# A change to a kernel

A Trainium2 kernel in Tile. Each change is traced through the code before it is run; then its result is given, and at the end why.

## The inputs

From the reference program:

~~~python
D_MODEL = 1024
BATCH = 1
SEQ = 256
DEPTH = 1
CHUNK = 64
Q_BLOCK = 128
MLA_HEADS = 8
Q_LORA = 384
KV_LORA = 256
NOPE_DIM = 64
ROPE_DIM = 32
V_DIM = 64
ROPE_THETA = 10000.0
POOL_WIDTH = 512
POOL_WINDOWS = (2, 4, 8, 16)
N_POOL_GROUPS = len(POOL_WINDOWS)
POOL_GROUP_DIM = POOL_WIDTH // N_POOL_GROUPS
MEM_LEN = 256
MEM_HEADS = 4
MEM_HEAD_DIM = D_MODEL // MEM_HEADS
N_GROUPS = 4
EXPERTS_PER_GROUP = 8
N_EXPERTS = N_GROUPS * EXPERTS_PER_GROUP
EXPERT_FF = 256
TOP_K = 2
EPS = 1e-6
IN_SPLITS = tuple(int(v) for v in np.cumsum([Q_LORA, KV_LORA, ROPE_DIM, POOL_WIDTH, D_MODEL]))
IN_COLS = Q_LORA + KV_LORA + ROPE_DIM + POOL_WIDTH + 2 * D_MODEL
DEPTH_2 = 2
GRID_W = 64
HEAD_DIM = 64
A_Q_HEADS = 8
A_KV_HEADS = 2
A_GROUP = A_Q_HEADS // A_KV_HEADS
B_HEADS = 4
B_V_DIM = 2 * HEAD_DIM
A_WIDTH = A_Q_HEADS * HEAD_DIM
B_WIDTH = B_HEADS * B_V_DIM
A_Q_COLS = A_Q_HEADS * HEAD_DIM
A_KV_COLS = A_KV_HEADS * HEAD_DIM
B_QK_COLS = 2 * B_HEADS * HEAD_DIM
N_BRANCH = 2
def setup_inputs(seed=0):
    out = dict(first_inputs(seed))
    for name, value in second_inputs(seed + 1).items():
        if name != "x":
            out[name + "_2"] = value
    return out
def setup_inputs(seed=0):
    import zlib
    import numpy as np
    out = dict(_drawn_inputs(seed))
    spreads = {}
    factors = {'mix_norm_g': 4.214,
     'q_norm_g': 8.0,
     'kv_norm_g': 7.362,
     'xattn_norm_g': 8.0,
     'mem_norm_g': 7.152,
     'b_router_group': 8.0,
     'b_router_expert': 4.045,
     'final_norm_g': 3.037,
     'ada_b_2': 4.83,
     'norm_g_2': 7.346,
     'qk_g_2': 8.0,
     'lam_p_2': 3.19,
     'subln_g_2': 38.707,
     'b_gate_2': 51.074,
     'final_g_2': 8.304}
    for name, (base, spread) in spreads.items():
        noise = np.random.default_rng([zlib.crc32(name.encode()), seed]).standard_normal(out[name].shape)
        drawn = base * np.exp(spread * noise) if base else spread * noise
        out[name] = __import__('jax').numpy.asarray(drawn.astype(out[name].dtype))
    for name, factor in factors.items():
        out[name] = (out[name] * factor).astype(out[name].dtype)
    return out
~~~

## The kernel

This version passes the check below. Parts that the changes do not touch are left out, as marked.

~~~python
import math
from contextlib import ExitStack
import numpy as np
import concourse.bass as bass
import concourse.tile as tile
from concourse import mybir
from concourse.bass import ds
F32 = mybir.dt.float32
F32R = mybir.dt.float32r
I32 = mybir.dt.int32
AF = mybir.ActivationFunctionType
ALU = mybir.AluOpType
AX = mybir.AxisListType
PSUM = bass.MemoryType.PSUM
P = 128
D = 1024
S = 256
NT = 2
KD = D // P
EPS = 1e-6
NEG = -1.0e30
FF = 2816
FB = 256
NFB = FF // FB
DEPTH2 = 2
CAP = 32
MIX_S4 = 9
MOE_URG = 300
MOE_R0 = 2
MOE_WX = 3
MOE_SP = 2
MOE_T = 0
MOE_WP = 2
# ... lines 34 to 40 stand in the diff
N_RAW = 4
N_HI = 8
LAG = 2
def _constants():
    c = {}
    p = np.arange(P)
    c["ident"] = np.eye(P, dtype=np.float32)
    c["ones"] = np.ones((P, P), np.float32)
    tri = (p[:, None] < p[None, :]).astype(np.float32)
    iota = np.broadcast_to(np.arange(CAP, dtype=np.float32), (P, CAP))
    down = np.broadcast_to(np.arange(8, 0, -1, dtype=np.float32), (P, 8))
    blk = np.zeros((P, NGRP, 32), np.float32)
    for j in range(NGRP):
        blk[p, j, EPG * j + p // CAP] = 1.0
    c["moe"] = np.concatenate([tri, iota, blk.reshape(P, -1), down], axis=1)
    mq = np.zeros((2, S), np.float32)
    mk = np.zeros((2, S), np.float32)
# ... lines 58 to 64 left out
    for g, w in enumerate((2, 4, 8, 16)):
# ... lines 66 to 89 left out
def _kp(w):
    k, n = w.shape
    return w.reshape(k // P, P, n).transpose(1, 0, 2).reshape(P, -1)
# ... lines 93 to 123 left out
COL_OFF, NCOL = _offsets([(n, _COLW[n]) for n, _ in _COLS])
ROW_OFF, NROW = _offsets([(n, w) for n, w, _ in _ROWS])
ROW_W = {n: w for n, w, _ in _ROWS}
class Piece:
    __slots__ = ("key", "kind", "n", "src", "off", "raw", "hi", "lo", "tag", "t_load", "t_hi", "place")
    def __init__(self, key, kind, n, src):
        self.key, self.kind, self.n, self.src = key, kind, n, src
        self.off = self.raw = self.hi = self.lo = self.tag = None
        self.t_load = self.t_hi = -LAG
    def half(self, i):
        if self.tag is None and len(self.place[0]) == 2:
            return self.place[0][i]
        raw = self.place[0][0] if self.tag is None else self.raw
        return raw[:, i * 512:(i + 1) * 512]
class Stream:
    def __init__(self, K, order):
        self.K = K
        self.rec = order is None
        self.order = [] if order is None else order
        self.pos = self.i_dma = self.i_hi = self.i_lo = self.clock = 0
        self.live = {"raw": 0, "hi": 0, "lo": 0}
        self.cap = {"raw": N_RAW, "hi": N_HI, "lo": N_HI}
        self.hold = math.inf
        self.extra = []
        self.deferred = []
        self.ada_done = {}
    def _load(self, p, tag):
        K = self.K
        p.tag, p.t_load = tag, self.clock
        if tag is None:
            p.place = self.extra.pop(0)
            n = PIECE // len(p.place[0])
            for i, x in enumerate(p.place[0]):
                K.nc.sync.dma_start(x, K.piece_ap(p)[:, i * n:(i + 1) * n])
        else:
            self.live[tag] += 1
            p.raw = K.wpool.tile([P, PIECE], F32, name="w", tag=tag, bufs=self.cap[tag])
            K.nc.sync.dma_start(p.raw[:, : p.n], K.piece_ap(p))
    @staticmethod
    def _halves(p):
        return [slice(c, min(c + 512, p.n)) for c in range(0, p.n, 512)]
    def _hi(self, p):
        K = self.K
        self.live["hi"] += 1
        p.t_hi = self.clock
        p.hi = K.wpool.tile([P, PIECE], F32R, name="whi", tag="hi", bufs=N_HI)
        for sl in self._halves(p):
            K.nc.scalar.activation(p.hi[:, sl], p.raw[:, sl], AF.Copy)
    def _lo(self, p):
        K = self.K
        self.live["lo"] += 1
        p.lo = K.wpool.tile([P, PIECE], F32R, name="wlo", tag="lo", bufs=N_HI)
        for sl in self._halves(p):
            K.nc.vector.tensor_sub(p.lo[:, sl], p.raw[:, sl], p.hi[:, sl].bitcast(F32))
        self.live[p.tag] -= 1
        p.raw = None
    def pump(self, upto=-1, raw=N_RAW):
        if self.rec:
            return
        order, live, cap = self.order, self.live, dict(self.cap, raw=raw)
        moved = True
        while moved:
            moved = False
            while self.i_lo < self.i_hi:
                p = order[self.i_lo]
                must = self.i_lo <= upto
                if self.i_lo >= self.hold and p.kind != "R" and not must:
                    break
                if p.kind == "S":
                    if live["lo"] >= cap["lo"] or not must and self.clock - p.t_hi < LAG:
                        break
                    self._lo(p)
                elif p.kind == "A":
                    if not must and self.clock - p.t_load < LAG:
                        break
                    self._ada(p)
                self.i_lo += 1
                moved = True
            while self.i_hi < self.i_dma:
                p = order[self.i_hi]
                if p.kind == "S":
                    if self.i_hi >= self.hold and self.i_hi > upto:
                        break
                    if live["hi"] >= cap["hi"] or live["lo"] >= cap["lo"] or self.i_hi > upto and self.clock - p.t_load < LAG:
                        break
                    self._hi(p)
                self.i_hi += 1
                moved = True
            while self.i_dma < len(order):
# ... lines 213 to 219 stand in the diff
                moved = True
    def hold_after(self, n):
        if not self.rec:
            at = [i for i, p in enumerate(self.order) if i >= self.pos and p.kind == "S"]
            self.hold = at[n] if n < len(at) else math.inf
    def _run_deferred(self, force=None):
        keep = []
        for due, name, fn in self.deferred:
            if due <= self.clock or name == force:
                fn()
            else:
                keep.append((due, name, fn))
        self.deferred = keep
    def get(self, key, kind, n, src):
        self.clock += 1
        if self.rec:
            p = Piece(key, kind, n, src)
            self.order.append(p)
            self._load(p, "raw")
            if kind == "S":
                self._hi(p)
                self._lo(p)
            return p
        while self.order[self.pos].kind == "A":
            self.pump(self.pos)
            self.pos += 1
        p = self.order[self.pos]
        assert p.key == key, (p.key, key)
        self.pump(self.pos)
        self._run_deferred()
        assert p.kind == "R" or p.lo is not None
        self.pos += 1
        return p
    def done(self, *ps):
        for p in ps:
            if p.kind == "S":
                self.live["hi"] -= 1
                self.live["lo"] -= 1
            elif p.tag is not None:
                self.live[p.tag] -= 1
            elif p.place[1]:
                self.extra.append(p.place)
            p.raw = p.hi = p.lo = None
        self.pump()
    def _ada(self, p):
        _, l, m, i = p.key
        self.K.ada_piece(l, m, i, p.raw)
        self.live[p.tag] -= 1
        p.raw = None
        if i == KD - 1:
            self.deferred.append((self.clock + 2, (l, m), lambda: self.K.ada_finish(l, m)))
    def ada_need(self, l, m):
        if (l, m) not in self.ada_done:
            if self.rec:
                self.order.append(Piece(("need", l, m), "N", 0, None))
                for i in range(KD):
                    p = Piece(("ada", l, m, i), "A", PIECE, None)
                    self._load(p, "raw")
                    self._ada(p)
            else:
                at = next((i for i, p in enumerate(self.order) if p.key == ("ada", l, m, KD - 1)))
                if self.i_lo <= at:
                    self.pump(at)
            self._run_deferred((l, m))
        return self.ada_done[(l, m)]
def _ada_src(l, m, i):
    return lambda inp: inp["ada_w_2"][l][i * P:(i + 1) * P, m * D:(m + 1) * D]
def plan(order):
    seq = [p for p in order if p.kind != "N"]
    need = {}
    n = 0
    for p in order:
        if p.kind == "N":
# ... lines 293 to 295 left out
    first = next(i for i, p in enumerate(seq) if p.key[0] == "ffn")
    moe = next(i for i, p in enumerate(seq) if p.kind == "R")
    vecs = sorted(need)
    at = []
    early = vecs[:ADA_EARLY]
    k = 0
    tot = KD * len(early)
    for l, m in early:
        for i in range(KD):
            at.append((8 + (moe - 16 - 8) * (k + 1) / tot, (l, m, i)))
# ... lines 306 to 308 left out
    tot = KD * len(late)
    k = 0
    for l, m in late:
        for i in range(KD):
            at.append((first + 12 + (end - first - 12) * (k + 1) / tot, (l, m, i)))
            k += 1
    cap = len(seq)
    for i in reversed(range(len(at))):
        l, m, q = at[i][1]
        cap = min(cap, need[(l, m)] - 8 - (KD - 1 - q), at[i][0])
        at[i] = (cap, at[i][1])
    out = []
    j = 0
    for i, p in enumerate(seq):
        while j < len(at) and at[j][0] <= i:
            l, m, q = at[j][1]
            out.append(Piece(("ada", l, m, q), "A", PIECE, _ada_src(l, m, q)))
            j += 1
        out.append(Piece(p.key, p.kind, p.n, p.src))
# ... lines 328 to 330 left out
class Kernel:
    def __init__(self, ctx, tc, aps, order, stop=None):
# ... lines 333 to 336 left out
        self.wpool = e(tc.tile_pool(name="wpool", bufs=1))
        self.psum = e(tc.tile_pool(name="psum", bufs=1, space=PSUM))
        self._tags = {}
        self.S = Stream(self, order)
# ... lines 341 to 344 left out
    def piece_ap(self, p):
        if self.S.rec:
            return self.a["w"][0: P * p.n].rearrange("(p n) -> p n", p=P)
        if p.kind == "R":
            return self.a["wm"][p.off][:, : p.n]
        return self.a["w"][p.off: p.off + P * p.n].rearrange("(p n) -> p n", p=P)
    def ct(self, shape, dt=F32, name="c", tag=None, bufs=1):
        return self.cpool.tile(shape, dt, name=name, tag=tag or name, bufs=bufs)
    def ps(self, tag, name="ps"):
        bufs = {"acc": 4, "mm": 2, "tr": 2}[tag]
        return self.psum.tile([P, 512], F32, name=name, tag=tag, bufs=bufs)
    def load(self, dst, src):
        self.tc.keep_in_program_order(self.nc.scalar.dma_start(dst, src))
    def row(self, dst, name, off=0, n=None, pin=True):
        n = ROW_W[name] if n is None else n
# ... lines 360 to 365 left out
    def mm3(self, out, xh, xl, wh, wl, start, stop):
        mm = self.nc.tensor.matmul
        mm(out, lhsT=xh, rhs=wh, start=start, stop=False)
        mm(out, lhsT=xh, rhs=wl, start=False, stop=False)
        mm(out, lhsT=xl, rhs=wh, start=False, stop=stop)
# ... lines 371 to 393 left out
    def ss(self, dst, src, scale=1.0):
        junk = self.ct([P, 512], mybir.dt.bfloat16, name="junk")
# ... lines 396 to 406 left out
    def split_T(self, hi, lo, src, gain=None):
        A, V = self.nc.scalar, self.nc.vector
        if gain is None:
            A.activation(hi, src, AF.Copy)
            V.tensor_sub(lo, src, hi.bitcast(F32))
        else:
            A.activation(hi, src, AF.Identity, scale=gain)
            V.scalar_tensor_tensor(lo, src, gain, hi.bitcast(F32), op0=ALU.mult, op1=ALU.subtract)
    def transpose_split(self, hi, lo, src, kts, t, k0=0):
        for b in range(0, kts, 4):
            n = min(4, kts - b)
            o = self.ps("tr")
# ... lines 419 to 421 left out
            sl = (slice(None), slice(k0 + b, k0 + b + n), slice(t * P, (t + 1) * P))
            self.split_T(hi[sl], lo[sl], ov)
    def defer(self, n, fn):
        self._later.append([n, fn])
    def tick(self):
        due = []
        for x in self._later:
            x[0] -= 1
            if x[0] <= 0:
                due.append(x)
# ... lines 432 to 438 left out
    def dense(self, name, hi, lo, kt, width, src, evac, cb=512, tag="acc", outer=None, mid=None, pre=None, post=None):
# ... lines 440 to 442 left out
        else:
            groups = [([b], b == 0 and mid is not None or b == nb - 1 and post is not None) for b in range(nb)]
        for gi, (blocks, out) in enumerate(groups):
            last = gi == len(groups) - 1
            parts = []
            for b in blocks:
                n = min(cb, width - b * cb)
                per = min(kt, PIECE // n)
                parts += [(b, n, g, min(per, kt - g)) for g in range(0, kt, per)]
            got, outs = {}, {}
            steps = [(t, q) for t in range(NT) for q in parts] if out else [(t, q) for q in parts for t in range(NT)]
            for si, (t, (b, n, g, gn)) in enumerate(steps):
                if (b, g) not in got:
                    sl = (g * P, (g + gn) * P, b * cb, b * cb + n)
                    got[b, g] = self.S.get((name, b, g), "S", gn * n,
                                           lambda inp, sl=sl: _kp(src(inp)[sl[0]:sl[1], sl[2]:sl[3]]))
# ... lines 459 to 462 left out
                for k in range(gn):
                    sk = (slice(None), g + k, slice(t * P, (t + 1) * P))
                    self.mm3(o, hi[sk], lo[sk], p.hi[:, k * n:(k + 1) * n], p.lo[:, k * n:(k + 1) * n],
                             g + k == 0, g + k == kt - 1)
                if last and post is not None and si == len(steps) - 1:
                    post(0)
                if g + gn == kt:
                    evac(t, b, o)
                    if pre is not None:
                        pre(t, b)
                if t == 1:
                    self.S.done(p)
                if gi == 0 and mid is not None and t == 0 and (b, n, g, gn) == parts[-1]:
# ... lines 476 to 480 left out
    def run(self, gen):
        for _ in gen:
# ... lines 483 to 494 left out
    def ada_piece(self, l, m, i, raw):
        V = self.nc.vector
        if i == 0:
            self.ada_acc = self.ct([P, D], name="adaacc", bufs=2)
        acc = self.ada_acc
        c = self.c_act[:, i:i + 1]
        for sl in (slice(0, 512), slice(512, D)):
            if i == 0:
                V.tensor_scalar(acc[:, sl], raw[:, sl], c, None, op0=ALU.mult)
            else:
                V.scalar_tensor_tensor(acc[:, sl], raw[:, sl], c, acc[:, sl], op0=ALU.mult, op1=ALU.add)
        self.ada_accs[(l, m)] = acc
    def ada_finish(self, l, m):
        nc = self.nc
        acc = self.ada_accs.pop((l, m))
        if m % 3 == 2:
            r = self.ct([P, D], name="growt", tag="grow", bufs=3)
            self.row(r, "ada_b", (l * 9 + m) * D, D)
            for h in range(2):
                o = self.ps("tr")
                nc.tensor.matmul(o, lhsT=self.ones, rhs=acc[:, h * 512:(h + 1) * 512], start=True, stop=True)
                nc.vector.tensor_add(r[:, h * 512:(h + 1) * 512], r[:, h * 512:(h + 1) * 512], o)
        else:
            r = self.ct([P, KD], name="acolt", tag="acol", bufs=6)
            o = self.ps("tr")
            for k in range(KD):
                nc.tensor.matmul(o[:, k: k + 1], lhsT=acc[:, k * P:(k + 1) * P], rhs=self.ones[:, 0:1],
                                 start=True, stop=True)
            nc.vector.tensor_add(r, o[:, :KD], self.gcol("ada_b", (l * 9 + m) * 8, 8))
# ... lines 524 to 526 left out
        self.S.ada_done[(l, m)] = r
    def xs_tile(self, dt=F32, name="xs"):
        return self.cpool.tile([P, D], dt, name=name, tag="xs", bufs=2)
    def gain_row(self, name, pin=True):
        r = self.ct([P, D], name="growt", tag="grow", bufs=3)
        self.row(r, name, pin=pin)
        return r
    def build(self):
# ... lines 535 to 537 left out
        self.h = [self.ct([P, D], name=f"h{t}") for t in range(NT)]
        self.cst = self.ct([P, 256], name="cst")
        self.ident, self.ones = self.cst[:, 0:128], self.cst[:, 128:256]
        self.cols = self.ct([P, NCOL], name="cols")
        self.xh = self.ct([P, KD, S], F32R, name="xh")
        self.xl = self.ct([P, KD, S], F32R, name="xl")
        self.ada_accs = {}
        self.c_act = self.ct([P, 8], name="c_act")
# ... lines 546 to 549 left out
        self.S.pump(raw=2)
# ... lines 551 to 553 left out
        self.S.pump()
# ... lines 555 to 559 left out
        for f in (self.mixer, self.cross_moe, self.block2):
            norm = f(norm)
            if self.stop == f.__name__ or norm is None:
                break
        self.flush()
        if norm is not None and not isinstance(norm, NormOut):
# ... lines 566 to 569 left out
    def mixer(self, nrm):
# ... lines 571 to 573 left out
        with self.phase("mix1") as pool:
            def s4(shape, dt=F32, name="s4"):
                return pool.tile(shape, dt, name=name, tag="s4", bufs=12)
            def pt(shape, name="pt"):
                return pool.tile(shape, F32, name=name, tag="pt", bufs=4)
            kvrow = pt([P, 256], "kvrow")
            qrow = pt([P, 384], "qrow")
            self.row(kvrow, "kv_norm_g")
            self.row(qrow, "q_norm_g")
            pos = self.ct([P, 2], I32, name="pos")
            invf = self.ct([P, 16], name="invf")
            self.load(pos, a["pos"])
            self.load(invf, a["invf"])
            cs = self.ct([P, 2, 2, 16], name="cs")
            rs = nrm.rs
            def tables():
                posf = self.small(2)
                V.tensor_copy(posf, pos)
                ang = self.ct([P, 2, 16], name="ang")
                for t in range(NT):
                    V.tensor_scalar(ang[:, t], invf, posf[:, t: t + 1], None, op0=ALU.mult)
                kk = self.ct([P, 2, 16], name="kk")
# ... lines 596 to 615 left out
            kvT = [s4([P, 2, S], F32R, name="kvT") for _ in range(2)]
            qnT = [s4([P, 3, S], F32R, name="qnT") for _ in range(2)]
# ... lines 618 to 633 left out
            self.run(self.dense("w_kv", self.xh, self.xl, 8, 288, lambda i: w_in(i)[:, 384:672], kvz_ev, cb=288,
                                mid=lambda: nrm.post(1)))
            tables()
            self.run(self.dense("w_q", self.xh, self.xl, 8, 384, lambda i: w_in(i)[:, 0:384], qz_ev, cb=384))
            kc = [s4([P, 8, 96], name="kc") for _ in range(2)]
# ... lines 639 to 652 left out
            pw = pt([P, 4, P], "pw")
# ... lines 654 to 658 left out
            for t in range(NT):
                kr = kvz[:, t, 256:288].unsqueeze(1)
                o = self.ct([P, 2, 1, 16], name="ro", bufs=2)
                rope(kr, t, 1, o[:, 0], o[:, 1])
                V.tensor_copy(kc[t][:, :, 64:96], kr.to_broadcast([P, 8, 32]))
            self.run(self.dense("w_u", self.xh, self.xl, 8, 512, lambda i: w_in(i)[:, 672:1184], u_ev))
            self.flush()
            self.run(self.dense("kv_up", kvT[0], kvT[1], 2, 1024, lambda i: i["w_kv_up"][0], kv_ev))
            qc = [s4([P, 8, 96], name="qc") for _ in range(2)]
            def q_ev(t, b, o):
                V.tensor_scalar(qc[t][:, 4 * b:4 * b + 4, :], o.rearrange("p (h c) -> p h c", h=4), rq[t], None, op0=ALU.mult)
                tmp = pt([P, 2, 4, 16])
# ... lines 671 to 673 left out
            for gp in range(2):
                o = self.ps("acc")
# ... lines 676 to 681 left out
            ga = [s4([P, D], name=f"ga{t}") for t in range(NT)]
            gb = [s4([P, D], name=f"gb{t}") for t in range(NT)]
# ... lines 684 to 694 left out
            poolT = [s4([P, 4, S], F32R, name="poolT") for _ in range(2)]
            def pool_y():
                for gp in range(2):
                    o = self.ps("acc")
# ... lines 699 to 705 left out
            self._filler = [
                self.dense("w_gb", self.xh, self.xl, 8, 1024, lambda i: w_in(i)[:, 2208:3232], gate_ev(gb)),
                self.dense("w_pb", poolT[0], poolT[1], 4, 1024, lambda i: i["w_pool_branch"][0], pb_ev),
                self.dense("w_ga", self.xh, self.xl, 8, 1024, lambda i: w_in(i)[:, 1184:2208], gate_ev(ga)),
# ... lines 710 to 714 left out
            def head_T(half):
                for src, m in ((qc, 0), (kc, 1)):
                    x = s4([98, 4, S], name="qkT")
                    qkT.append(x)
# ... lines 719 to 721 left out
                        o = self.ps("tr")
# ... lines 723 to 729 left out
            def scores(hp):
# ... lines 731 to 741 left out
                p0, p1 = pt([P, 2, P], "p0"), pt([P, 2, S], "p1")
# ... lines 743 to 750 left out
            def values(hp, p0, p1, rc):
                pTs = []
                for jj in range(2):
                    o = self.ps("tr")
                    self.tr(o[:, 0:P], p0[:, jj])
                    self.tr(o[:, P:2 * P], p1[:, jj, 0:P])
                    self.tr(o[:, 2 * P:3 * P], p1[:, jj, P:S])
                    pT = pt([P, 3, P], "pT")
                    if jj == 0:
                        V.tensor_copy(pT, o[:, : 3 * P].rearrange("p (j c) -> p j c", j=3))
                    else:
                        A.activation(pT, o[:, : 3 * P].rearrange("p (j c) -> p j c", j=3), AF.Copy)
                    pTs.append(pT)
                self.fill(1)
                ov = self.ps("tr")
                for jj in range(2):
                    hd = 2 * hp + jj
                    pT = pTs[jj]
                    T.matmul(ov[:, jj * 128: jj * 128 + 64], lhsT=pT[:, 0], rhs=vv[:, 0, hd], start=True, stop=True)
                    T.matmul(ov[:, jj * 128 + 64: jj * 128 + 128], lhsT=pT[:, 1], rhs=vv[:, 0, hd], start=True, stop=False)
                    T.matmul(ov[:, jj * 128 + 64: jj * 128 + 128], lhsT=pT[:, 2], rhs=vv[:, 1, hd], start=False, stop=True)
                rv = rc.rearrange("p (t j) -> p j t", t=2).unsqueeze(3).to_broadcast([P, 2, 2, 64])
                V.tensor_tensor(OO[:, :, 2 * hp:2 * hp + 2, :].rearrange("p t j d -> p j t d"),
                                ov[:, :256].rearrange("p (j t d) -> p j t d", j=2, t=2), rv, op=ALU.mult)
# ... lines 775 to 777 left out
            for hp in range(4):
# ... lines 779 to 782 left out
                values(hp, *p)
                self.fill(2)
            OT = [s4([P, 4, S], F32R, name="OT") for _ in range(2)]
# ... lines 786 to 792 left out
            yT = lambda t: self.transpose_split(self.xh, self.xl, ga[t], KD, t)
            self.run(self.dense("w_ab", OT[0], OT[1], 4, 1024, lambda i: i["w_attn_branch"][0], ab_ev, outer=2, post=yT))
            nxt = NormGain(self, "xattn_norm_g")
            self.run(self.dense("w_mo", self.xh, self.xl, 8, 1024, lambda i: i["w_mix_out"][0], self.res_ev(0.5),
# ... lines 797 to 799 left out
    def res_ev(self, f):
        def ev(t, b, o):
            d = self.h[t][:, b * 512:(b + 1) * 512]
            self.nc.vector.scalar_tensor_tensor(d, o, f, d, op0=ALU.mult, op1=ALU.add)
        return ev
# ... lines 805 to 807 left out
    def cross(self, nrm, pool):
        nc, a = self.nc, self.a
        A, V, T = nc.scalar, nc.vector, nc.tensor
        def s8(shape, dt=F32, name="s8"):
            return pool.tile(shape, dt, name=name, tag="s8", bufs=6)
        def pt(shape, name="pt"):
            return pool.tile(shape, F32, name=name, tag="pt", bufs=5)
        mem = s8([P, 2, D], name="mem")
# ... lines 816 to 818 left out
        mT = [s8([P, KD, S], F32R, name="mT") for _ in range(2)]
        mrs = [None, None]
        rs = nrm.rs
        mkT = s8([P, KD, S], name="mkT")
        mv = s8([P, 2, D], name="mv")
        def mem_T(t):
# ... lines 825 to 828 left out
            mrs[t] = self.rstd(st, D)
            self.defer(1, lambda: self.transpose_split(mT[0], mT[1], mem[:, t], KD, t))
        def to_T(dst, src, t, b):
            o = self.ps("tr")
# ... lines 833 to 835 left out
        def T_ev(dst, r, blk):
            def f(t, b, o):
                k = pt([P, 512], "zT")
# ... lines 839 to 845 left out
        qT = s8([P, KD, S], name="qT")
        def proj(b):
            sl = slice(b * 512, (b + 1) * 512)
            sv = slice(D + b * 512, D + (b + 1) * 512)
            return [
                self.dense(f"w_xq{b}", self.xh, self.xl, 8, 512, lambda i: i["w_xq"][0][:, sl], T_ev(qT, rs, b),
# ... lines 852 to 862 left out
        OO = s8([P, 2, 4, S], name="OO")
        def scores(hp, t):
# ... lines 865 to 873 left out
            p = pt([P, 2, S], "p")
# ... lines 875 to 877 left out
            rc = self.small(2, "rc")
            V.reciprocal(rc, mx[:, 2:4])
            return p, rc
        def values(hp, t, p, rc):
            o = self.ps("tr")
            for u in range(2):
                for k in range(2):
                    self.tr(o[:, (2 * u + k) * P:(2 * u + k + 1) * P], p[:, u, k * P:(k + 1) * P])
            pT = pt([P, 2, 2, P], "pT")
            V.tensor_copy(pT, o.rearrange("p (u k c) -> p u k c", u=2, k=2))
            self.fill(1)
            ov = self.ps("tr")
            for u in range(2):
                hd = 2 * hp + u
                for k in range(2):
                    T.matmul(ov[:, u * S:(u + 1) * S], lhsT=pT[:, u, k], rhs=mv[:, k, hd * S:(hd + 1) * S],
                             start=(k == 0), stop=(k == 1))
# ... lines 895 to 900 stand in the diff
        self.load(nxt.cst, a["moe"])
        self.load(nxt.wr, a["w_router"].rearrange("(k p) n -> p k n", p=P))
        self.row(nxt.br, "b_router")
        self.fill(2)
        for t in range(NT):
            p = scores(0, t)
            self.fill(2)
            values(0, t, *p)
# ... lines 909 to 930 stand in the diff
            for k in range(4):
                self.tr(o[:, k * P:(k + 1) * P], src[:, (4 * hp + k) * P:(4 * hp + k + 1) * P])
            sl = (slice(None), slice(4 * hp, 4 * hp + 4), slice(t * P, (t + 1) * P))
# ... lines 934 to 959 stand in the diff
    def moe(self, nrm, pool):
        nc, a, S_ = self.nc, self.a, self.S
        A, V, T = nc.scalar, nc.vector, nc.tensor
        E = 32
        if True:
            def one(shape, dt=F32, name="m", bufs=1):
                return pool.tile(shape, dt, name=name, tag=name, bufs=bufs)
            def x8(shape, dt=F32, name="x8"):
                return pool.tile(shape, dt, name=name, tag="s8", bufs=6)
            def pt(shape, name):
                return pool.tile(shape, F32, name=name, tag="pt", bufs=5)
            cst, wr, br = nrm.cst, nrm.wr, nrm.br
# ... lines 972 to 987 stand in the diff
            xn, rs = nrm.xs, nrm.rs
            G = x8([P, 2, E, CAP], F32R, name="G")
            cw = one([P, 2, E + 1], name="cw")
            cwo = one([P, 2, E], name="cwo")
            msk = one([P, 2, E], F32R, name="msk")
            rts = [one([P, 128], name="rt", bufs=2) for _ in range(NT)]
            def route(t):
                lgo = self.ps("mm")
                for b in range(2):
                    o = self.ps("tr")
                    for k in range(4):
                        kt = 4 * b + k
                        self.tr(o[:, k * P:(k + 1) * P], xn[t][:, kt * P:(kt + 1) * P])
                    A.activation(xnT[:, 4 * b:4 * b + 4, t * P:(t + 1) * P], o.rearrange("p (k c) -> p k c", k=4), AF.Copy)
                for k in range(KD):
                    T.matmul(lgo[:, :36], lhsT=xnT[:, k, t * P:(t + 1) * P], rhs=wr[:, k], start=(k == 0), stop=(k == KD - 1))
                w = rts[t]
                lg, sel, ex = w[:, 0:36], w[:, 36:44], w[:, 44:76].rearrange("p (g e) -> p g e", g=4)
# ... lines 1006 to 1016 left out
                V.tensor_tensor(ex, lg[:, 4:36].rearrange("p (g e) -> p g e", g=4),
                                ohg.unsqueeze(2).to_broadcast([P, 4, 8]), op=ALU.mult)
                V.tensor_reduce(sel, ex.rearrange("p g e -> p e g"), axis=AX.X, op=ALU.add)
# ... lines 1020 to 1036 left out
            hi = [self.xh.rearrange("p k s -> p (k s)")[:, t * D:(t + 1) * D] for t in range(NT)]
            lo = [self.xl.rearrange("p k s -> p (k s)")[:, t * D:(t + 1) * D] for t in range(NT)]
# ... lines 1039 to 1049 left out
            def split(t, b):
                sl = slice(b * 512, (b + 1) * 512)
                A.activation(hi[t][:, sl], xn[t][:, sl], AF.Copy)
                V.tensor_sub(lo[t][:, sl], xn[t][:, sl], hi[t][:, sl].bitcast(F32))
            for _ in range(MOE_R0):
# ... lines 1055 to 1067 left out
                o = self.ps("tr")
# ... lines 1069 to 1080 left out
            def gather(q):
                x = x8([P, KD, 2 * P], name="xg")
                xg.append(x)
                es, gs = slice(8 * q, 8 * q + 8), slice(q * 256, (q + 1) * 256)
# ... lines 1085 to 1087 left out
                def mm(o, k2, t):
                    for kk in range(2):
                        c = (2 * k2 + kk) * P
                        ok = o[:, kk * 256:(kk + 1) * 256]
                        T.matmul(ok, lhsT=hi[t][:, c:c + P], rhs=Gr[:, t, gs], start=(t == 0 and kk == 0), stop=False)
                        T.matmul(ok, lhsT=lo[t][:, c:c + P], rhs=Gr[:, t, gs], start=False, stop=(t == 1 and kk == 1))
# ... lines 1094 to 1100 left out
                if q == 0:
                    o = [self.ps("acc", "xg") for _ in range(4)]
# ... lines 1103 to 1116 left out
                        o = self.ps("tr")
# ... lines 1118 to 1122 left out
            def slot_weights(q):
                o = self.ps("tr")
# ... lines 1125 to 1129 left out
                js = slice(2 * q, 2 * q + 2)
# ... lines 1131 to 1136 left out
            GT = x8([P, NGRP, S], F32R, name="GT")
            def g_T(j2):
                o = self.ps("tr")
# ... lines 1140 to 1143 left out
            acc = [[self.ps("acc", f"macc{t}{b}") for b in range(2)] for t in range(NT)]
            def combine(j, yh, yl, bs=(0, 1)):
                for b in bs:
                    for t in range(NT):
                        for i, y in enumerate((yh, yl)):
                            T.matmul(acc[t][b], lhsT=GT[:, j, t * P:(t + 1) * P], rhs=y[:, b * 512:(b + 1) * 512],
                                     start=(j == 0 and i == 0), stop=(j == NGRP - 1 and i == 1))
            def src(j, h, kind, k, b=0):
                def f(i):
                    out = []
                    for e in range(EPG * j + 2 * h, EPG * j + 2 * h + 2):
                        if kind == "gu":
                            out += [i["w_exp_gate"][0, e][k * P:(k + 1) * P], i["w_exp_up"][0, e][k * P:(k + 1) * P]]
                        else:
                            out.append(i["w_exp_down"][0, e][k * P:(k + 1) * P, b * 512:(b + 1) * 512])
# ... lines 1159 to 1161 left out
            for j in range(NGRP):
                gu = self.ps("mm")
                for k in range(KD):
                    for h in range(2):
                        p = S_.get(("gu", j, k, h), "R", PIECE, src(j, h, "gu", k))
                        for e in (2 * h, 2 * h + 1):
                            c = (j % 2) * P + e * CAP
                            T.matmul(gu[e * CAP:(e + 1) * CAP, :], lhsT=xg[j // 2][:, k, c:c + CAP],
                                     rhs=p.half(e % 2), start=(k == 0), stop=(k == KD - 1),
                                     tile_position=(0, e * CAP))
                        S_.done(p)
# ... lines 1173 to 1178 left out
                si = pt([P, FB], name="si")
                A.activation(si, gu[:, :FB], AF.Silu, scale=rss[:, j:j + 1])
                hid = pt([P, FB], name="hid")
# ... lines 1182 to 1184 left out
                o = self.ps("tr")
                for k in range(2):
                    self.tr(o[:, k * P:(k + 1) * P], hid[:, k * P:(k + 1) * P])
                hT = pt([P, 2, P], name="hT")
                V.tensor_copy(hT, o[:, :256].rearrange("p (k c) -> p k c", k=2))
                ys = [self.ps("tr", "y"), self.ps("mm", "y")]
                if j < NGRP - 1:
                    yh, yl = self.xs_tile(F32R, "yh"), self.xs_tile(F32R, "yl")
                else:
                    y = x8([P, 2, D], F32R, name="y")
# ... lines 1195 to 1198 left out
                if j == NGRP - 1:
                    S_.hold_after(MOE_SP)
                for b in range(2):
                    for k, h in ((0, 0), (0, 1), (1, 0), (1, 1)):
                        p = S_.get(("dn", j, k, b, h), "R", PIECE, src(j, h, "dn", k, b))
# ... lines 1204 to 1207 left out
                        S_.done(p)
                    sl = slice(b * 512, (b + 1) * 512)
                    with self.tc.high_priority(MOE_URG if j == NGRP - 1 else 0):
                        A.activation(yh[:, sl], ys[b], AF.Copy)
                        V.tensor_sub(yl[:, sl], ys[b], yh[:, sl].bitcast(F32))
                        if j == NGRP - 1:
                            combine(j, yh, yl, (b,))
                            for t in range(NT):
                                self.res_ev(1.0)(t, b, acc[t][b])
                                fin.pre(t, b)
                if j == OVF_AT:
                    overflow()
            S_.hold = math.inf
            with self.tc.issue_after(fin.last[MOE_T][0]), self.tc.issue_after(fin.last[MOE_T][1]):
                S_.pump()
# ... lines 1223 to 1229 left out
    def overflow(self, xnT, cwo, rs, cnti, pool):
# ... lines 1231 to 1234 left out
        w = [pool.tile([P, 512], F32, name="wo", tag="pt", bufs=5) for _ in range(2)]
        si, hid, hT = (pool.tile([P, FB], F32, name=x, tag="pt", bufs=5) for x in ("si", "hid", "hT"))
        wc = pool.tile([P, 1], F32, name="wc")
        gu, tp = self.ps("mm"), self.ps("tr")
        with self.tc.If(n > CAP):
            with self.tc.For_i(0, NGRP, 1) as j:
                for e in range(EPG):
                    sl = slice((e % 2) * 512, (e % 2 + 1) * 512)
# ... lines 1243 to 1246 left out
                    for t in range(NT):
                        for k in range(KD):
                            if k % 2 == 0:
                                load(k // 2)
                            T.matmul(gu, lhsT=xnT[:, k, t * P:(t + 1) * P], rhs=w[k % 2], start=(k == 0),
                                     stop=(k == KD - 1))
# ... lines 1253 to 1258 left out
                        for b in range(2):
# ... lines 1260 to 1263 left out
                            self.res_ev(1.0)(t, b, gu)
    def res_gate(self, t, b, o, row, f):
        V = self.nc.vector
        tmp = self.ct([P, 512], name="rg", tag="xf", bufs=2)
        sl = slice(b * 512, (b + 1) * 512)
# ... lines 1269 to 1283 left out
    def ffn(self, l, w, nrm, nxt):
        nc, S_ = self.nc, self.S
        A, V, T = nc.scalar, nc.vector, nc.tensor
        with self.phase(f"ffn{l}{w}") as pool:
            i3 = 2 * w
            def gu_src(i):
                def f(inp):
                    sl = slice(i * FB, (i + 1) * FB)
                    return np.concatenate([inp["ffn_wg_2"][l, w][:, sl], inp["ffn_wu_2"][l, w][:, sl]], axis=1)
                return f
            acc = [[self.ps("acc", f"facc{t}{b}") for b in range(2)] for t in range(NT)]
            prod = {}
            def gu_part(o, t, q, p):
                for k in range(2):
                    kt = 2 * q + k
                    sl = (slice(None), kt, slice(t * P, (t + 1) * P))
                    self.mm3(o, self.xh[sl], self.xl[sl], p.hi[:, k * 512:(k + 1) * 512],
                             p.lo[:, k * 512:(k + 1) * 512], kt == 0, kt == KD - 1)
# ... lines 1302 to 1308 left out
            def tp(i, t):
                o = self.ps("tr")
# ... lines 1311 to 1313 left out
                hi = pool.tile([P, 2, P], F32R, name="hTh", tag="hTh", bufs=4)
                lo = pool.tile([P, 2, P], F32R, name="hTl", tag="hTl", bufs=4)
                self.split_T(hi, lo, o[:, :256].rearrange("p (k c) -> p k c", k=2))
                hT[(i, t)] = (hi, lo)
            def down(i, t, ps):
                hi, lo = hT.pop((i, t))
                for k in range(2):
                    for b in range(2):
                        sl = slice(b * 512, (b + 1) * 512)
                        self.mm3(acc[t][b], hi[:, k], lo[:, k], ps[k].hi[:, sl], ps[k].lo[:, sl],
                                 i == 0 and k == 0, i == NFB - 1 and k == 1)
            def dn_get(i):
                return [S_.get(("dn2", l, w, i, k), "S", PIECE,
                               lambda inp, k=k: inp["ffn_wd_2"][l, w][i * FB + k * P:i * FB + (k + 1) * P])
                        for k in range(2)]
            def gu_get(i, q):
                return S_.get(("ffn", l, w, i, q), "S", PIECE, lambda inp: _kp(gu_src(i)(inp)[q * 256:(q + 1) * 256]))
            got, o = {}, {}
            for t in range(NT):
                for i in range(2):
                    o[i, t] = self.ps("mm")
                    for q in range(4):
# ... lines 1336 to 1338 left out
                        if t == 1:
                            S_.done(got[i, q])
# ... lines 1341 to 1349 left out
            S_.done(*p)
            for i in range(2, NFB - 1):
                o = [self.ps("mm") for _ in range(NT)]
                for q in range(4):
# ... lines 1354 to 1358 left out
                    S_.done(p)
# ... lines 1360 to 1363 left out
                S_.done(*p)
            i = NFB - 1
            ps = [gu_get(i, q) for q in range(4)]
            def last(t):
                o = self.ps("mm")
                for q in range(4):
                    gu_part(o, t, q, ps[q])
                    if t == 1:
                        S_.done(ps[q])
# ... lines 1373 to 1380 left out
            row = S_.ada_need(l, 3 * i3 + 2)
            def fin(t):
                for b in range(2):
                    self.res_gate(t, b, acc[t][b], row, 0.5)
# ... lines 1385 to 1388 left out
            S_.done(*p0)
            tp(i, 1)
            down(i, 1, p1)
            S_.done(*p1)
# ... lines 1393 to 1395 left out
    def mix2(self, l, nrm, nxt):
        nc, a, S_ = self.nc, self.a, self.S
        A, V, T = nc.scalar, nc.vector, nc.tensor
        lam_init = 0.8 - 0.6 * float(np.exp(-0.3 * l))
        with self.phase(f"mix2{l}") as pool:
            def s4(shape, dt=F32, name="s4"):
                return pool.tile(shape, dt, name=name, tag="s4", bufs=MIX_S4)
            def pt(shape, name="pt"):
                return pool.tile(shape, F32, name=name, tag="pt", bufs=MIX_PT)
# ... lines 1405 to 1409 left out
            dist = pt([P, 512], "dist")
# ... lines 1411 to 1413 left out
            lp = pt([P, 256], "lp")
# ... lines 1415 to 1422 left out
            def tables():
# ... lines 1424 to 1427 left out
                neg = pt([P, 128], "neg")
# ... lines 1429 to 1435 left out
                lt = pt([P, 2, 64], "lt")
# ... lines 1437 to 1446 left out
                o = self.ps("tr")
# ... lines 1448 to 1450 left out
            def d_ev(t, b, o):
                z = pt([P, 512], "z")
                A.activation(z, o, AF.Copy, scale=1.0 if b else SC)
                to_T(kdT if b else qdT, z, t)
            self.run(self.dense(("qkd", l), self.xh, self.xl, 8, 1024, lambda i: w_in(i)[:, 768:1792], d_ev, outer=2,
# ... lines 1456 to 1461 left out
            st = [one([P, 4, 10], name="st10", bufs=2) for _ in range(NT)]
            def rope(out, o, n, t, j):
                ov = o.rearrange("p (h a u b) -> p h a u b", h=n, a=2, u=2)
                tmp = pt([P, n * 64], "rtmp")
# ... lines 1466 to 1473 left out
                sq = pt([P, n * 64], "sq")
# ... lines 1475 to 1478 left out
            def qa_ev(t, b, o):
                z = pt([P, 512], "zqa")
                rope(z, o, 8, t, 0)
                to_T(qaT, z, t)
            def ka_ev(t, b, o):
                A.activation(va[:, t], o[:, 128:256], AF.Copy)
                z = pt([P, 128], "zka")
# ... lines 1486 to 1489 left out
                kd2 = pt([P, 2, 2, 64], "kdup")
# ... lines 1491 to 1494 left out
            ga = [s4([P, D], name=f"ga{t}") for t in range(NT)]
            gb = [s4([P, D], name=f"gb{t}") for t in range(NT)]
# ... lines 1497 to 1515 left out
            self._filler = [
                self.dense(("vd", l), self.xh, self.xl, 8, 512, lambda i: w_in(i)[:, 1792:2304], vd_ev),
                self.dense(("qa", l), self.xh, self.xl, 8, 512, lambda i: w_in(i)[:, 0:512], qa_ev),
                self.dense(("ka", l), self.xh, self.xl, 8, 256, lambda i: w_in(i)[:, 512:768], ka_ev, cb=256),
# ... lines 1520 to 1535 left out
                o = self.ps("tr")
# ... lines 1537 to 1565 left out
                ov = self.ps("tr")
# ... lines 1567 to 1581 left out
                o = self.ps("tr")
# ... lines 1583 to 1605 left out
                ov = self.ps("tr")
# ... lines 1607 to 1671 left out
        sl = slice(b * 512, (b + 1) * 512)
# ... lines 1673 to 1681 left out
class NormFirst(NormGain):
# ... lines 1683 to 1694 left out
    def post(self, t):
        K = self.K
        for b in range(2):
            o = K.ps("tr")
            for k in range(4):
                kt = 4 * b + k
                K.tr(o[:, k * P:(k + 1) * P], K.h[t][:, kt * P:(kt + 1) * P])
            xf = K.ct([P, 4, P], name="xf", tag="xf", bufs=2)
# ... lines 1703 to 1727 left out
class NormMod:
# ... lines 1729 to 1746 left out
    def post(self, t):
# ... lines 1748 to 1752 left out
        for b in range(2):
            o = K.ps("tr")
            for k in range(4):
                kt = 4 * b + k
                K.tr(o[:, k * P:(k + 1) * P], xs[:, kt * P:(kt + 1) * P])
            xf = K.ct([P, 4, P], name="xf", tag="xf", bufs=2)
            for k in range(4):
                kt = 4 * b + k
# ... lines 1761 to 1765 left out
            hi = K.xh[:, 4 * b:4 * b + 4, t * P:(t + 1) * P]
            lo = K.xl[:, 4 * b:4 * b + 4, t * P:(t + 1) * P]
# ... lines 1768 to 1782 left out
        sl = slice(b * 512, (b + 1) * 512)
# ... lines 1784 to 1842 left out
def kernel(**inputs):
    from concourse.bass_utils import run_bass_kernel_spmd
    _, order, _ = _build(None)
# ... lines 1846 to 1848 left out
~~~

## The check

Each version is built for the chip and then run in the instruction-level simulator with its race detector on. The run must end, and the outputs must be finite and agree with the reference within bounds. A version can fail by a data race, a semaphore race, a deadlock, NaN or inf, wrong values, a read of memory that it has not written, or a refusal by the build. The simulator fills memory that was never written with NaN and refuses most reads of bytes that still belong to an earlier tile. Tile gives a tile its slot at its first write; tiles of one tag take their slots in the order in which the code first writes them, while other ready work may be reordered; a deadlock over slots is found when the kernel is built.

## Change 1, to the kernel above

~~~diff
--- before.py
+++ after.py
@@ -34,7 +34,7 @@
 MOE_RP = 100
 MIX_PT = 6
 URGENT = 30
-OVF_AT = 0
+OVF_AT = 1
 NGRP = 8
 EPG = 4
 PIECE = 1024
@@ -213,7 +213,9 @@
                 p = order[self.i_dma]
                 tags = ["raw", "hi", "lo"] if p.kind == "R" and self.i_lo >= self.i_dma else ["raw"]
                 tag = next((x for x in tags if live[x] < cap[x]), None)
-                if tag is None and not (p.kind == "R" and self.extra):
+                if p.kind == "R" and self.extra:
+                    tag = None
+                elif tag is None:
                     break
                 self._load(p, tag)
                 self.i_dma += 1
@@ -895,6 +897,14 @@
             V.tensor_tensor(OO[:, t, 2 * hp:2 * hp + 2], ov.rearrange("p (u c) -> p u c", u=2),
                             rc.unsqueeze(2).to_broadcast([P, 2, S]), op=ALU.mult)
         nxt = NormGain(self, "ffn_norm_g")
+        ex = self.S.extra
+        ex += [([self.ct([P, D], name="adaacc", bufs=2)], True) for _ in range(2)]
+        xf = [self.ct([P, 4, P], name="xf", bufs=2) for _ in range(2)]
+        ex.append(([x.rearrange("p k c -> p (k c)") for x in xf], True))
+        ex += [([self.ct([P, D], name="wgrow", tag="grow", bufs=3)], False) for _ in range(2)]
+        def more(reuse):
+            w = s8([P, 2, PIECE], name="w")
+            self.S.extra += [([w[:, i]], reuse) for i in range(2)]
         n = 128 + CAP + 256 + 8
         m = self.ct([P, n + KD * 36 + 36], name="mcst")
         nxt.cst, nxt.wr, nxt.br = m[:, :n], m[:, n:n + KD * 36].rearrange("p (k n) -> p k n", k=KD), m[:, n + KD * 36:n + KD * 36 + 36]
@@ -909,22 +919,21 @@
             self.fill(1)
         self.fill_all()
         self.flush()
+        more(True)
+        more(False)
         wo = {}
-        def xo_get(q, b):
-            wo[q, b] = self.S.get(("w_xo", q, b), "S", PIECE,
-                                  lambda i: _kp(i["w_xo"][0][q * 256:(q + 1) * 256, b * 512:(b + 1) * 512]))
-        def part(t, b, kh, o):
-            for q in (2 * kh, 2 * kh + 1):
-                if t == 0:
-                    xo_get(q, b)
-                p = wo[q, b]
-                for k in range(2):
-                    kt = 2 * q + k
-                    sk = (slice(None), kt, slice(t * P, (t + 1) * P))
-                    sl = slice(k * 512, (k + 1) * 512)
-                    self.mm3(o, self.xh[sk], self.xl[sk], p.hi[:, sl], p.lo[:, sl], kt == 0, kt == KD - 1)
-                if t == 1:
-                    self.S.done(p)
+        def part(t, b, q, o):
+            if (q, b) not in wo:
+                wo[q, b] = self.S.get(("w_xo", q, b), "S", PIECE,
+                                      lambda i: _kp(i["w_xo"][0][q * 256:(q + 1) * 256, b * 512:(b + 1) * 512]))
+            p = wo[q, b]
+            for k in range(2):
+                kt = 2 * q + k
+                sk = (slice(None), kt, slice(t * P, (t + 1) * P))
+                sl = slice(k * 512, (k + 1) * 512)
+                self.mm3(o, self.xh[sk], self.xl[sk], p.hi[:, sl], p.lo[:, sl], kt == 0, kt == KD - 1)
+            if t == 1:
+                self.S.done(p)
         def oT(hp, t):
             o = self.ps("tr")
             src = OO[:, t].rearrange("p h c -> p (h c)")
@@ -934,26 +943,33 @@
             self.split_T(self.xh[sl], self.xl[sl], o.rearrange("p (k c) -> p k c", k=4))
         p = scores(1, 0)
         oT(0, 0)
-        acc = [self.ps("acc", "xo") for _ in range(2)]
-        for b in range(2):
-            part(0, b, 0, acc[b])
+        oT(0, 1)
+        acc = [[self.ps("acc", "xo") for _ in range(2)] for _ in range(NT)]
+        for q in range(2):
+            for t in range(NT):
+                part(t, 0, q, acc[t][0])
         values(1, 0, *p)
         p = scores(1, 1)
+        more(False)
         oT(1, 0)
-        oT(0, 1)
+        for q in range(2):
+            for t in range(NT):
+                part(t, 1, q, acc[t][1])
+        values(1, 1, *p)
+        self.S.extra += [([pt([P, 512], "wpt") for _ in range(2)], False) for _ in range(MOE_WP)]
         for b in range(2):
-            part(0, b, 1, acc[b])
-            self.res_ev(1.0)(0, b, acc[b])
+            for q in (2, 3):
+                part(0, b, q, acc[0][b])
+            self.res_ev(1.0)(0, b, acc[0][b])
             nxt.pre(0, b)
-        values(1, 1, *p)
-        oT(1, 1)
+            if b == 0:
+                oT(1, 1)
         def tail():
             for b in range(2):
-                o = self.ps("acc", "xo")
-                for kh in range(2):
-                    part(1, b, kh, o)
+                for q in (2, 3):
+                    part(1, b, q, acc[1][b])
                     yield
-                self.res_ev(1.0)(1, b, o)
+                self.res_ev(1.0)(1, b, acc[1][b])
                 nxt.pre(1, b)
         nxt.tail = tail()
         return nxt
@@ -972,16 +988,7 @@
             tri, iota = cst[:, 0:128], cst[:, 128:128 + CAP]
             down = cst[:, 128 + CAP + 256:]
             blk = cst[:, 128 + CAP:128 + CAP + 256].rearrange("p (j e) -> p j e", j=NGRP)
-            xf = [self.ct([P, 4, P], name="xf", bufs=2) for _ in range(2)]
-            ws = [x8([P, 2, PIECE], name="w") for _ in range(MOE_WX)]
             xnT = x8([P, KD, S], name="xnT")
-            ex = [([self.ct([P, D], name="adaacc", bufs=2)], True) for _ in range(2)]
-            ex.append(([x.rearrange("p k c -> p (k c)") for x in xf], True))
-            ex += [([self.ct([P, D], name="wgrow", tag="grow", bufs=3)], False) for _ in range(2)]
-            ex += [([w[:, i]], n == 0) for n, w in enumerate(ws) for i in range(2)]
-            ex += [([pt([P, 512], "wpt") for _ in range(2)], False) for _ in range(MOE_WP)]
-            S_.extra += ex
-            S_.pump()
             trr, onr = one([P, P], F32R, name="trr"), one([P, P], F32R, name="onr")
             A.activation(trr, tri, AF.Copy)
             A.activation(onr, self.ones, AF.Copy)
~~~

### Trace

1. Hunks in diff order.
 - `OVF_AT` goes from 0 to 1, so `overflow()` is traced after group j=1. This lengthens the lives of `xnT` and `rs`.
 - `pump`: an R piece takes a place from `extra` before any of the tags raw, hi and lo.
 - `cross`: two `adaacc` tiles, two `xf`, two `grow` and the `more` helper (tag s8) are registered after `nxt` is made.
 - `part` goes from halves `kh` to single `q`, and t=0 and t=1 are interleaved. `acc` becomes four PSUM tiles of tag acc.
 - `oT(0,1)` moves earlier and `oT(1,1)` moves inside the b loop. The wpt places (tag pt) are registered after `values(1, 1, *p)`.
 - `tail` runs only q=2,3.
 - `moe` loses its own registration and its `S_.pump()`.

2. Arithmetic of w_xo. `oT(0,t)` writes `xh`/`xl` blocks 0..3, columns of t, from heads 0 and 1 of `OO[:, t]`. `values(0, t, *p)` ran in the earlier loop for both t, so `oT(0,1)` has its data. `part(t,0,q)` and `part(t,1,q)` for q=0,1 read kt 0..3, which both transposes have written. `part(0,b,q)` for q=2,3 reads kt 4..7 after `oT(1, 0)`, which follows `values(1, 0, *p)`. The tail reads kt 4..7 of t=1 after `oT(1, 1)`, which follows `values(1, 1, *p)`. Does the early overwrite of `xh` destroy something read later? `fill_all()` and `flush()` precede it, and scores are fed from `qT`. Each accumulator sees kt=0 with start first and kt=7 with stop last. The values hold.

3. PSUM. Four acc tiles with `"acc": 4` are all live at once between the first parts and the tail. Their groups stay open together. The Trainium skill says a `first_mm` clears bits over its own 2 KiB bank only, and each tile of [P,512] F32 is one bank, so no group clears another. The other uses printed meanwhile are tr and mm. `gather(0)` wants four acc tiles, but no read that frees them waits for `gather(0)`. No cycle.

4. Piece order and release. The gets run (0,0),(1,0),(0,1),(1,1) as (q,b), then (2,0),(3,0),(2,1),(3,1). The recording pass runs the same code, so `assert p.key == key` holds. Each piece is finished once, at t=1. The last four wait for the tail; 4 hi and 4 lo of 8 are held.

5. How far ahead does the stream load? A raw buffer is held from load to `_lo`: two clocks to `_hi`, two more to `_lo`, unless `must`. Four raw buffers give at most one S piece per get, the consumption rate. Starting with four loaded at clock 0, forcing piece 0 at clock 1 loads piece 4, and so on. `lo` of item j+4 comes no earlier than four clocks after `lo` of item j, so the lead never grows past four; A pieces only delay it. Calling the w_xo pieces w0..w7, the get of w0 loads w4, and the get of w3 (q=1,b=1) loads w7.

6. Which R piece gets which place? In the pump at the get of w3, after w7 is loaded, R0.. find 2 adaacc + 1 xf pair + 2 grow + 6 halves of `w` = 11 extras: R0..R10. Raw is then full with w4..w7 and i_lo is behind, so the loop breaks. The wpt places are appended next. The get of w4 puts R11 and R12 into wpt, then R13 into raw.

7. Tag pt has 5 slots and wpt takes 4. Can `si`, `hid`, `hT` of j=0 starve? That would need a wpt piece among the dn pieces, index 16 on. R11 and R12 are gu pieces of j=0 (16 per group), read before `si` is written. Their slots come free, since the reuse flag is False. Had the hi/lo tags been filled before wpt, the index could have passed 15, but step 6 shows extras drained while i_lo still trails. The cross tiles `p` and `pT` are all traced before the wpt writes. Closed.

8. Tag s8, 6 slots. At the get of w3 the live tiles are `mkT`, `mv`, `qT`, `OO`; `mem` and both `mT` ended with the projections. Two `w` tiles fit at once. The third needs `qT` or `mkT`, both last read by `scores(1, 1)`, traced before that `more(False)`. No R piece is needed by those scores. Next comes `xnT` in the other slot, then `G` and xg[0] in those of `mv` and `OO`, both dead once `oT(1, 1)` is done. Three `w`, `xnT`, `G` and one xg make six.

9. With `OVF_AT = 1`, `xnT` lives through j=1. The set is then one reused `w`, `xnT`, `G`, `GT`, xg[0], xg[1]: six again, with the two other `w` tiles gone after pieces R7..R10 of j=0. xg[2] is needed only at j=4, and xg[0] dies after the gu of j=1. Only a gather(2) traced ahead of that gu could stick; the lines that call `gather` are left out. The five pt tiles of `overflow` come after `si`, `hid`, `hT` of j=1 have been read. Adding its residual one group later changes only summation order.

10. Tag adaacc. `plan` puts early ada pieces at or before moe-16, while R0 is loaded when w3 (moe-5) is got. `ada_finish` is due two clocks after the last piece, so it is already traced. Late ones start after the ffn begins. Closed.

11. Tag grow, 3 slots. wgrow is now first written before `nxt.pre(0, b)` rather than at the start of `moe`. If a gate row is live along with the ffn gain, R4's load waits for the gain's last read in the tail. All w_xo pieces are already issued, and row loads go through `nc.scalar.dma_start`. A gain first written inside `pre` could be starved; the body of `NormGain` is left out, though it is built with the row's name before use.

12. Names. In the printed lines of `moe`, the removed `xf`, `ws` and outer `ex` are not read; `route` binds its own `ex`. `half()` gets either one 1024-wide view or two 512-wide ones, as before. Every place is written by its DMA before a matmul reads it, and the tracked tiles supply the waits. The SBUF tags keep their shapes and counts, so space is unchanged.

13. Weighing. No fault follows from the printed lines. The riskiest new access is the wpt load sharing five pt slots with the j=0 expert tiles; it closes because extras are taken first, placing wpt at R11 and R12, before `si`. The remaining doubt is a slot deadlock through unseen gather or gain lines. The forecast is that the version passes.

Verdict before the run: it passes the check (chance of passing: 77 in 100).

### Result

The version passed the check.

## Why change 1 passed

A near version deadlocked:

~~~text
DeadlockException: Deadlock detected!
Tile GT_3001 (needed by I-3045, InstActivation from kernel.py::1145) is waiting for a slot of tag 's8' of pool 'cross' (bufs=6); all of that tag's slots are held by G_2771, w_2739, w_2740, w_2741, xg_2952, xnT_2742.
Tile ps_3067 (needed by I-3068, InstMatmult from kernel.py::1094) is waiting for a slot of tag 'tr' of pool 'psum' (bufs=2); all of that tag's slots are held by ps_3040, ps_3057.
Tile hid_3127 (needed by I-3128, InstTensorScalarPtr from kernel.py::1184) is waiting for a slot of tag 'pt' of pool 'cross' (bufs=5); all of that tag's slots are held by si_3125, wpt_2747, wpt_2748, wpt_2749, wpt_2750.
[cut]
~~~

From that version to this one (the hunks that bear on the fault; one other is left out):

~~~diff
--- before.py
+++ after.py
@@ -214,5 +214,7 @@
                 tags = ["raw", "hi", "lo"] if p.kind == "R" and self.i_lo >= self.i_dma else ["raw"]
                 tag = next((x for x in tags if live[x] < cap[x]), None)
-                if tag is None and not (p.kind == "R" and self.extra):
+                if p.kind == "R" and self.extra:
+                    tag = None
+                elif tag is None:
                     break
                 self._load(p, tag)
@@ -896,4 +898,12 @@
                             rc.unsqueeze(2).to_broadcast([P, 2, S]), op=ALU.mult)
         nxt = NormGain(self, "ffn_norm_g")
+        ex = self.S.extra
+        ex += [([self.ct([P, D], name="adaacc", bufs=2)], True) for _ in range(2)]
+        xf = [self.ct([P, 4, P], name="xf", bufs=2) for _ in range(2)]
+        ex.append(([x.rearrange("p k c -> p (k c)") for x in xf], True))
+        ex += [([self.ct([P, D], name="wgrow", tag="grow", bufs=3)], False) for _ in range(2)]
+        def more(reuse):
+            w = s8([P, 2, PIECE], name="w")
+            self.S.extra += [([w[:, i]], reuse) for i in range(2)]
         n = 128 + CAP + 256 + 8
         m = self.ct([P, n + KD * 36 + 36], name="mcst")
@@ -910,4 +920,6 @@
         self.fill_all()
         self.flush()
+        more(True)
+        more(False)
         wo = {}
         def part(t, b, q, o):
@@ -939,4 +951,5 @@
         values(1, 0, *p)
         p = scores(1, 1)
+        more(False)
         oT(1, 0)
         for q in range(2):
@@ -944,4 +957,5 @@
                 part(t, 1, q, acc[t][1])
         values(1, 1, *p)
+        self.S.extra += [([pt([P, 512], "wpt") for _ in range(2)], False) for _ in range(MOE_WP)]
         for b in range(2):
             for q in (2, 3):
@@ -975,14 +989,5 @@
             down = cst[:, 128 + CAP + 256:]
             blk = cst[:, 128 + CAP:128 + CAP + 256].rearrange("p (j e) -> p j e", j=NGRP)
-            xf = [self.ct([P, 4, P], name="xf", bufs=2) for _ in range(2)]
-            ws = [x8([P, 2, PIECE], name="w") for _ in range(MOE_WX)]
             xnT = x8([P, KD, S], name="xnT")
-            ex = [([self.ct([P, D], name="adaacc", bufs=2)], True) for _ in range(2)]
-            ex.append(([x.rearrange("p k c -> p (k c)") for x in xf], True))
-            ex += [([self.ct([P, D], name="wgrow", tag="grow", bufs=3)], False) for _ in range(2)]
-            ex += [([w[:, i]], n == 0) for n, w in enumerate(ws) for i in range(2)]
-            ex += [([pt([P, 512], "wpt") for _ in range(2)], False) for _ in range(MOE_WP)]
-            S_.extra += ex
-            S_.pump()
             trr, onr = one([P, P], F32R, name="trr"), one([P, P], F32R, name="onr")
             A.activation(trr, tri, AF.Copy)
~~~

The easiest place to break is tag `pt`: five slots, four taken by `wpt`, while j=0 still needs `si`, `hid`, `hT`. The rule, from the code and the message: a slot comes free only after its tile's last reader, so a `wpt` piece must be read before `hid`.

Each j uses 16 gate/up pieces, then 8 down pieces, so R0..R15 precede `hid`. The near version registers the places only in `moe`. By then R0..R3 fill raw and R4..R11 the four free hi and four free lo buffers, since w_xo holds four of each. The eleven other places take R12..R22, and `wpt` takes R23, the last down piece of j=0, and R24. `hid_3127` waits on `si_3125` and four `wpt` tiles, and both pairs are read after `hid`: R23 by the down matmuls of j=0, R24 by the gate/up matmuls of j=1. The three `w` tiles hold R17..R22, also down pieces, which is the `GT_3001` line; the `tr` line is likely downstream.

Here registration moves into `cross`. While raw holds the last four w_xo pieces, the eleven places take R0..R10, and `self.S.extra += [([pt([P, 512], "wpt") for _ in range(2)], False) for _ in range(MOE_WP)]` gives `wpt` R11 and R12. Extras-first alone would not rescue the near version; with early registration, tags-first would still give R12 and R13 (neither run).

The trace in hindsight. Steps 6 and 7 decided it: R11 and R12 recount correctly, and step 7 asked the question that the near version fails on.

Step 13 is false in its reason, "it closes because extras are taken first": early registration closes it, since tags-first would put `wpt` at R12 and R13, still below 16 (not run). The s8 counts of steps 8 and 9 recount to six and hold. The last sentence of step 9 is slightly off: in the printed lines `h` takes the `acc` sums only at j = `NGRP - 1`, after the overflow residual in both versions, so not even the summation order changes.

Steps 9 and 11 rested on left-out `gather` call sites and the `NormGain` body, and step 2 partly on left-out score lines. The pass settles the slot-deadlock doubts of 9 and 11 for the build; nothing ran on a chip.

To carry over. When prefetch buffers share a pool tag with working tiles, count which piece index each buffer receives at the moment it is registered, and check that its last read does not wait for the first working tile that needs the slot.
